# A change to a kernel

A Trainium2 kernel in raw Bass. Each change is traced through the code before it is run; then its result is given, and at the end why.

## The inputs

From the reference program:

~~~python
D_MODEL = 1024
BATCH = 1
SEQ = 512
DEPTH = 1
N_Q_HEADS = 16
N_KV_HEADS = 4
HEAD_DIM = 64
WINDOW = 128
ATTN_BLOCK = WINDOW
SSD_EXPAND = 2
D_INNER = SSD_EXPAND * D_MODEL
SSD_HEAD_DIM = 64
N_SSD_HEADS = D_INNER // SSD_HEAD_DIM
N_SSD_GROUPS = 4
D_STATE = 128
SSD_CONV = 4
CHUNK = 128
D_FF = 2816
FFN_CONV = 3
EPS = 1e-5
NEG = -1e30
Q_DIM = N_Q_HEADS * HEAD_DIM
KV_DIM = N_KV_HEADS * HEAD_DIM
BC_DIM = N_SSD_GROUPS * D_STATE
XBC_DIM = D_INNER + 2 * BC_DIM
IN_SPLITS = (Q_DIM, KV_DIM, KV_DIM, D_INNER, XBC_DIM, N_SSD_HEADS, D_MODEL, D_MODEL)
IN_DIM = sum(IN_SPLITS)
kernel_name = "hybrid_swa_sink_ssd_convffn"
_drawn_inputs = setup_inputs
def setup_inputs(seed: int = 0) -> dict:
    key = jax.random.key(seed)
    ks = jax.random.split(key, 24)
    f32 = jnp.float32
    nrm = lambda k, shape, scale: jax.random.normal(k, shape, f32) * scale
    dt0 = jnp.exp(jax.random.uniform(ks[9], (DEPTH, N_SSD_HEADS), f32,
                                     jnp.log(0.001), jnp.log(0.1)))
    return {
        "x": nrm(ks[0], (BATCH, SEQ, D_MODEL), 1.0),
        "norm1_w": 1.0 + nrm(ks[1], (DEPTH, D_MODEL), 0.02),
        "w_in": nrm(ks[2], (DEPTH, D_MODEL, IN_DIM), D_MODEL ** -0.5),
        "b_gate": nrm(ks[3], (DEPTH, 2 * D_MODEL), 0.02),
        "attn_sinks": nrm(ks[4], (DEPTH, N_Q_HEADS), 0.5),
        "w_attn_o": nrm(ks[5], (DEPTH, Q_DIM, D_MODEL), Q_DIM ** -0.5),
        "ssd_conv_w": nrm(ks[6], (DEPTH, SSD_CONV, XBC_DIM), SSD_CONV ** -0.5),
        "ssd_conv_b": nrm(ks[7], (DEPTH, XBC_DIM), 0.02),
        "dt_bias": dt0 + jnp.log(-jnp.expm1(-dt0)),
        "a_log": jnp.log(jax.random.uniform(ks[10], (DEPTH, N_SSD_HEADS), f32, 1.0, 16.0)),
        "d_skip": 1.0 + nrm(ks[11], (DEPTH, N_SSD_HEADS), 0.02),
        "ssd_norm_w": 1.0 + nrm(ks[12], (DEPTH, D_INNER), 0.02),
        "w_ssd_o": nrm(ks[13], (DEPTH, D_INNER, D_MODEL), D_INNER ** -0.5),
        "w_out": nrm(ks[14], (DEPTH, D_MODEL, D_MODEL), D_MODEL ** -0.5),
        "norm2_w": 1.0 + nrm(ks[15], (DEPTH, D_MODEL), 0.02),
        "w_up": nrm(ks[16], (DEPTH, D_MODEL, 2 * D_FF), D_MODEL ** -0.5),
        "ffn_conv_w": nrm(ks[17], (DEPTH, FFN_CONV, 2 * D_FF), FFN_CONV ** -0.5),
        "ffn_conv_b": nrm(ks[18], (DEPTH, 2 * D_FF), 0.02),
        "w_down": nrm(ks[19], (DEPTH, D_FF, D_MODEL), D_FF ** -0.5),
        "final_norm_w": 1.0 + nrm(ks[20], (D_MODEL,), 0.02),
    }
def setup_inputs(seed=0):
    import zlib
    import numpy as np
    out = dict(_drawn_inputs(seed))
    spreads = {}
    factors = {'norm1_w': 3.161,
     'b_gate': 8.0,
     'attn_sinks': 28.496,
     'ssd_conv_b': 3.838,
     'd_skip': 62.704,
     'ssd_norm_w': 5.556,
     'norm2_w': 4.27,
     'ffn_conv_b': 4.311,
     'final_norm_w': 8.709}
    for name, (base, spread) in spreads.items():
        noise = np.random.default_rng([zlib.crc32(name.encode()), seed]).standard_normal(out[name].shape)
        drawn = base * np.exp(spread * noise) if base else spread * noise
        out[name] = __import__('jax').numpy.asarray(drawn.astype(out[name].dtype))
    for name, factor in factors.items():
        out[name] = (out[name] * factor).astype(out[name].dtype)
    return out
~~~

## The kernel

This version passes the check below. Parts that the changes do not touch are left out, as marked.

~~~python
import concourse.bass as bass
from concourse import mybir
from contextlib import ExitStack
F32 = mybir.dt.float32
F32R = mybir.dt.float32r
I32 = mybir.dt.int32
ALU = mybir.AluOpType
ACT = mybir.ActivationFunctionType
AX = mybir.AxisListType
P = 128
SEQ, D = 512, 1024
NT = SEQ // P
KT = D // P
HQ, HKV, HD = 16, 4, 64
GQ = HQ // HKV
DI = 2 * D
NH, NG, NS = 32, 4, 128
HG = NH // NG
TG = DI // NG // P
XBC = DI + 2 * NG * NS
FF = 2816
FT = FF // P
EPS = 1e-5
NEG = -1e30
# ... lines 25 to 33 left out
CH = 2048
VW = HKV * HD + NH
CHUNKS = [("vd", 0), ("vd", 1), ("k", 0)] + [("q", i) for i in range(4)]
# ... lines 37 to 43 left out
SO_BANK = (0, 2, 4, 0)
# ... lines 45 to 47 left out
AT = {ch: n for n, ch in enumerate(CHUNKS)}
UP0 = AT[("up", 0)]
UP_LOOP = (1, FT // 2 - 1)
def is_loop(kind, i):
    return kind == "up" and UP_LOOP[0] <= i // 2 < UP_LOOP[1]
def opens_loop(kind, i):
    return kind == "up" and i == 2 * UP_LOOP[0]
FORM_B = ("vd", "out", "down")
DONE = {}
_n = 0
# ... lines 58 to 62 left out
VD_ORDER = ((0, 0), (0, 1), (0, 2), (1, 0), (1, 1), (1, 2), (0, 3), (1, 3))
for _k, _ct in enumerate(VD_ORDER):
    DONE[_ct] = _k + 1
DONE[0], DONE[1] = DONE[0, 3], DONE[1, 3]
N1_ORDER = ((0, 0), (1, 0), (0, 1), (2, 0), (1, 1), (2, 1), (3, 0), (3, 1))
N1_AT = {_th: _k + 1 for _k, _th in enumerate(N1_ORDER)}
_c2, _c3 = AT[("out", 2)], AT[("out", 3)]
for _p in range(4):
    DONE[_c2, _p], DONE[_c3, _p] = DONE[_c2 - 1] + 2 * _p + 1, DONE[_c2 - 1] + 2 * _p + 2
DONE[_c2] = DONE[_c2, 3]
N_ATT = NT * HKV
N_SSD = NG * NT
SLOTS = {"PE": 2, "ACT": 3, "DVE": 3, "POOL": 1}
ATT_STAGES = (
    ("PE", "scores", 1), ("PE", "probs_t", 6), ("PE", "values", 8), ("ACT", "own_scores", 1),
    ("ACT", "exponentials", 4), ("ACT", "probabilities", 5), ("ACT", "attended_left", 11), ("ACT", "attended_hi", 12),
    ("DVE", "mask_and_max", 1), ("DVE", "denominators", 4), ("DVE", "probs_t_masked", 8),
    ("DVE", "attended_sum", 11), ("DVE", "attended_lo", 12))
SSD_STAGES = (
    ("PE", "x_and_bc", 1), ("PE", "products", 4), ("ACT", "load_decay", -7),
    ("ACT", "load_start_decay", 4), ("ACT", "bc_out", 1), ("ACT", "start_decay", 5),
    ("ACT", "squares", 7), ("ACT", "clamp_0", -3), ("ACT", "clamp_1", -2), ("ACT", "decay", -1), ("DVE", "x_dt", 2),
    ("DVE", "decayed_cb", 3), ("DVE", "new_state", 5), ("DVE", "gated_y", 5), ("POOL", "mask_cb", 0),
    ("POOL", "x_skip_term", 1), ("POOL", "sum_tiles", 1))
RIDES = {}
def ride(engine, slot, what, n):
    RIDES.setdefault((engine, slot), []).append((n, what))
def first_unit(n):
    if n < N_SSD // 2:
        return 2 * AT[("ga", 0)] + 2.125 * n
    return 2 * AT[("xs", 6)] - 1 + 1.875 * (n - N_SSD // 2)
ATT_AT = (-4.5, -3.25, -2, -0.75, 0.75, 2.5, 4.25, 6, 7.75, 9.25, 11, 12.5, 13.75, 15, 16.25, 17.5)
for _n in range(N_ATT):
    for _e, _w, _v in ATT_STAGES:
        ride(_e, int((2 * AT[("bc", 0)] + ATT_AT[_n]) * SLOTS[_e]) + _v, _w, _n)
for _n in range(N_SSD):
    for _e, _w, _v in SSD_STAGES:
        if _n == 0 and _w == "load_decay":
            _v = -6
        ride(_e, int(first_unit(_n) * SLOTS[_e]) + _v, _w, _n)
for _g in range(NG):
    _n = _g * NT + NT - 1
    _u = int(first_unit(_n)) + 4
    _last = _g == NG - 1
    _u += 0 if _last else 1
    ride("PE", 2 * _u - 1, "sum_features", _n)
    ride("PE", 2 * _u + (3 if _last else 5), "spread_rms", _n)
# ... lines 110 to 120 left out
def rides_at(engine, c, u, slot=0):
    return sorted(RIDES.get((engine, SLOTS[engine] * (2 * c + u) + slot), []),
                  key=lambda r: r[0] if isinstance(r[0], int) else r[0][0] * NT + NT - 1.5)
def att_step(n):
    return 2 * (n // 8) + n % 2, (n % 8) // 2
def hybrid_layer(nc, x, norm1_w, w_in, b_gate, attn_sinks, w_attn_o, ssd_conv_w, ssd_conv_b, dt_bias,
# ... lines 127 to 129 left out
    with ctx:
        base = 16512
        def sb(name, shape, kb, dt=F32):
            return nc.alloc_sbuf_tensor_at(name, shape, dt, offset=base + int(kb * 1024))
# ... lines 134 to 138 left out
        xs = sb("xs", [P, 16, SEQ], 80)
# ... lines 140 to 142 left out
        bc = sb("bc", [P, 2 * NG, SEQ], 144)
# ... lines 144 to 148 left out
        cacc = sb("conv_acc", [P, 2, SEQ], 184)
        cth = sb("conv_tanh", [P, 2, SEQ], 188)
# ... lines 151 to 163 left out
        S = sb("scores", [P, 2, GQ, P], 128)
        Pr = sb("probs", [P, 2, GQ, P], 132)
# ... lines 166 to 192 left out
        ones = sb("ones", [P, P], 192.5)
# ... lines 194 to 209 left out
        PS = ctx.enter_context(nc.psum_tensor("banks", [P, 8, 512], F32))
        NX = XBC // P
        PARAM_SIZES = (5 * NX, 4 * FT + 32, 4 * FT)
        CW = lambda k, t: cwh[:, k * NX + t:k * NX + t + 1]
        CB = lambda t: cwh[:, 4 * NX + t:4 * NX + t + 1]
        bg0 = 4 * FT
        snw = pcol[:, 1, bg0 + 16:bg0 + 32]
        def FW(k, j, f):
            if j:
                return fwh[:, k, bass.ds(f, 1)]
            return pcol[:, 1 + k // 2, bass.ds((k % 2) * 2 * FT + f, 1)]
        ss, sd, rs = small[:, 0:8], small[:, 8:16], small[:, 16:24]
        mx, m_, nm, rsum, es, den, rden = [small[:, 104 + 8 * k:112 + 8 * k].rearrange("p (b j) -> p b j", b=2)
                                           for k in range(7)]
# ... lines 224 to 231 left out
        acs_d = nc.dram_tensor("acs_scratch", [NH, SEQ], F32, kind="Internal").ap()
        mixa_d = nc.dram_tensor("mixa_scratch", [KT, P, SEQ], F32, kind="Internal").ap()
        gs_d = nc.dram_tensor("gs_scratch", [KT, P, SEQ], F32, kind="Internal").ap()
        PARAM_ROWS = [
# ... lines 236 to 247 left out
        def sem(name):
            return ctx.enter_context(nc.semaphore(name))
# ... lines 250 to 254 left out
        w_rounded, w_split = sem("w_rounded"), sem("w_split")
        consts = sem("consts")
        pcols_t, pcols = sem("param_transposed"), sem("params_ready")
        gemm_done = sem("gemm_done")
        n_sq, n_sd, n_rs, n_sc, n_tp, n_hi, n_lo = [sem("n_" + s) for s in (
            "squared", "root", "rstd", "scaled", "transposed", "hi", "lo")]
        n_tab = sem("root_table")
        qk_ready = sem("qk_ready")
        v_ready = sem("v_ready")
        spc, spa, spd, da_ready = sem("softplus_abs"), sem("softplus_exp"), sem("softplus_steps"), sem("da_ready")
        acs_mm, acs_ev, acs_out, acs_tp, acs_nat = [sem("acs_" + s) for s in ("mm", "copied", "stored", "t", "nat")]
        c_acc, c_tap, c_tanh, c_out = [sem("conv_" + s) for s in ("bias", "tap", "tanh", "out")]
        z_tanh, z_out = sem("z_tanh"), sem("z_out")
        g_tanh, ao_out, gs_tanh = sem("ga_tanh"), sem("ao_gated"), sem("gs_tanh")
        ao_sp = [sem(f"ao_spilled{j}") for j in range(2)]
        gs_sp = [sem(f"gs_spilled{j}") for j in range(2)]
        a_sc, a_cur, a_sel, a_max, a_m, a_nm, a_exp, a_es, a_den, a_rd, a_pr = [sem("att_" + s) for s in (
            "scores", "cur", "selected", "max", "m", "negm", "exp", "sink", "den", "rden", "probs")]
        a_df = sem("att_sinkdiff")
        a_left, a_sum = sem("att_left"), sem("att_summed")
        a_tp, a_ptm, a_pv, a_oh, a_ol = [sem("att_" + s) for s in (
            "transposed", "pt_masked", "pv", "hi", "lo")]
        d_ab = [sem(f"ssd_acs_in{i}") for i in range(3)]
        d_e2 = sem("ssd_acs2_in")
        (d_x, d_bc, d_bcs, d_cbm, d_seg, d_exp, d_m, d_e2x, d_dd, d_de, d_cd, d_ddt, d_xc, d_xcd, d_dxs, d_stm,
# ... lines 280 to 295 left out
        def down_tiles(i):
            sizes = (3, 3, 4, 4, 4, 4)
            kc = i % 6
            return sum(sizes[:kc]), sizes[kc]
# ... lines 300 to 302 left out
            def cols(w, k0, nk, c0, nc_):
                return w[k0 * P:(k0 + nk) * P, c0:c0 + nc_].rearrange("(t p) n -> p t n", p=P)
# ... lines 305 to 342 left out
        def tiles_in(c):
            kind, i = CHUNKS[c]
            if kind == "vd":
                return 4, VW
            if kind == "down":
                return down_tiles(i)[1], 512
            return (4, 512) if kind == "out" else (KT, 256)
        def halves(c):
            n, w = tiles_in(c)
            return (0, (n // 2) * w), ((n // 2) * w, n * w)
# ... lines 353 to 358 left out
        def first_pair(it):
            return isinstance(it, int) and it == 0
        def tile_of(buf, f):
            return buf[:, f, :] if isinstance(f, int) else buf[:, bass.ds(f, 1), :].rearrange("p one l -> p (one l)")
        block = ctx.enter_context(nc.Block())
        @block.sync
        def _(eng):
            def load_up(it, j):
                c = UP0 + j
                slot = raw[:, c % 2, :].rearrange("p (t n) -> p t n", t=KT)
                eng.wait_ge(w_split, 4 * it + 2 * (c - 1))
                src = w_up[0][:, bass.ds(256 * it + j * FF, 256)].rearrange("(t p) n -> p t n", p=P)
                eng.dma_start(slot, src).then_inc(w_in_slot[c % 2], 16)
            for c in range(len(CHUNKS)):
                if opens_loop(*CHUNKS[c]):
                    with eng.Fori(*UP_LOOP) as it:
                        for j in range(2):
                            load_up(it, j)
                if is_loop(*CHUNKS[c]):
                    continue
                for t in ((0,), (1, 2, 3))[c] if c < 2 else ():
                    eng.dma_start(xnat[:, t, :], x[0, t * P:(t + 1) * P, :]).then_inc(x_in[t], 16)
                if c >= 2:
                    eng.wait_ge(w_split, 2 * (c - 1))
                for dst, src in chunk_dmas(c):
                    eng.dma_start(dst, src).then_inc(w_in_slot[c % 2], 16)
                if c == 1:
                    for dst, src in PARAM_ROWS:
                        eng.dma_start(dst, src).then_inc(params_in, 16)
                if c == AT[("so", (2, 1))]:
                    eng.wait_ge(gemm_done, DONE[AT[("gs", 3)]])
                    eng.dma_start(h[:, :, :], x[0].rearrange("(t p) n -> p t n", p=P)).then_inc(h_in, 16)
                if c == AT[("out", 3)]:
                    eng.wait_ge(gemm_done, DONE[AT[("so", (3, 1))]])
                    eng.dma_start(n2row[:, :], norm2_w[0].unsqueeze(0).broadcast_to([P, D])).then_inc(n2_in, 16)
                if c == AT[("down", 3)]:
                    eng.wait_ge(gemm_done, DONE[AT[("up", 21)]])
                    eng.dma_start(fnw[:, :], final_norm_w.unsqueeze(0).broadcast_to([P, D])).then_inc(fnw_in, 16)
            for t in range(NT):
                for nh in range(2) if t == NT - 1 else (slice(0, 2),):
                    if t < NT - 1 or nh == 0:
                        eng.wait_ge(f_left, t + 1)
                    if t < NT - 1 or nh == 1:
                        eng.wait_ge(f_right, t + 1)
                    cols = slice(0, D) if t < NT - 1 else slice(nh * 512, nh * 512 + 512)
                    eng.dma_start(out[0, t * P:(t + 1) * P, cols], fo[:, t, cols]).then_inc(f_st, 16)
            eng.wait_ge(f_st, 16 * (NT + 1))
        @block.gpsimd
        def _(eng):
            n = [0]
            def made(ins):
                n[0] += 1
                ins.then_inc(consts, 1)
# ... lines 412 to 426 left out
            for c, (kind, i) in enumerate(CHUNKS):
                if kind == "so" and i[1] == 1:
                    if i[0] == 0:
                        eng.wait_ge(c_out, 24)
                    for j in range(2):
                        f = 2 * i[0] + j
# ... lines 433 to 435 left out
                        else:
                            eng.wait_ge(so_lo, 2 * (i[0] - 1) + j + 1)
                        eng.dma_start(cacc[:, j, :], mixa_d[f]).then_inc(so_in[j], 16)
                        eng.dma_start(cth[:, j, :], gs_d[f]).then_inc(so_in[j], 16)
                for u in range(2):
                    if kind == "ao":
                        eng.wait_ge(ao_out, 2 * i + u + 1)
                        eng.dma_start(mixa_d[2 * i + u], cacc[:, u, :]).then_inc(ao_sp[u], 16)
                    if kind == "gs":
                        eng.wait_ge(gs_tanh, 2 * i + u + 1)
                        eng.dma_start(gs_d[2 * i + u], cth[:, u, :]).then_inc(gs_sp[u], 16)
                    for n, what in rides_at("POOL", c, u):
                        if what == "mask_cb":
                            eng.wait_ge(d_bcs, n + 1)
                            eng.tensor_tensor(bncb[:, P:2 * P], bncb[:, P:2 * P], tri[:, :],
                                              ALU.mult).then_inc(d_cbm, 1)
                        elif what == "x_skip_term":
                            g, cc = n // NT, n % NT
                            eng.wait_ge(d_x, n + 1)
                            eng.wait_ge(pcols, 11)
                            v_ = xs[:, TG * g:TG * g + TG, cc * P:(cc + 1) * P]
                            eng.tensor_tensor(v_, v_, dsk[:, TG * g:TG * g + TG].unsqueeze(2)
                                              .broadcast_to([P, TG, P]), ALU.mult).then_inc(d_dxs, 1)
                        elif what == "sum_tiles":
                            eng.wait_ge(d_sq, n + 1)
                            if n:
                                eng.wait_ge(d_s2, n)
                            eng.tensor_tensor(sq1[:, :], yo[:, 0:2 * P], yo[:, 2 * P:4 * P], ALU.add).then_inc(d_s1, 1)
                            eng.wait_ge(d_s1, n + 1)
                            g, cc = n // NT, n % NT
                            if g:
                                eng.wait_ge(d_sum, g)
                            eng.tensor_tensor(sq2[:, cc, :], sq1[:, 0:P], sq1[:, P:2 * P], ALU.add).then_inc(d_s2, 1)
        @block.scalar
        def _(eng):
            A = nc.scalar
            def split(c, pairs=0):
                eng.wait_ge(w_in_slot[c % 2], 16 * pairs + loads_before[c])
                if c >= 4:
                    eng.wait_ge(gemm_done, 4 * pairs + DONE[c - 2])
                for lo_, hi_ in halves(c):
                    A.activation(whi[:, c % 2, lo_:hi_], raw[:, c % 2, lo_:hi_], ACT.Copy).then_inc(w_rounded, 1)
            def norm_square(t, k, src, scratch, total, root):
                if k:
                    eng.wait_ge(n_sq, k)
                A.activation(scratch, src[:, t, :], ACT.Square, accum_out=total[:, t:t + 1]).then_inc(n_sq, 1)
                eng.wait_ge(n_sq, k + 1)
                A.activation(root[:, t:t + 1], total[:, t:t + 1], ACT.Sqrt, bias=epsc, scale=1.0 / D).then_inc(n_sd, 1)
            def norm_round(t, k, hi):
                for hf in range(2):
                    eng.wait_ge(n_tp, 2 * k + hf + 1)
                    A.activation(hi[:, hf * KT // 2:(hf + 1) * KT // 2, t * P:(t + 1) * P],
                                 PS[:, 4 + 2 * (t % 2) + hf, :].rearrange("p (k l) -> p k l", l=P),
                                 ACT.Copy).then_inc(n_hi, 1)
            def rides(c, u, slot):
                for n, what in rides_at("ACT", c, u, slot):
# ... lines 492 to 498 left out
                    elif what == "own_scores":
                        eng.wait_ge(a_sc, n + 1)
                        if n >= 2:
                            eng.wait_ge(a_exp, GQ * (n - 1))
                        sv = PS[:, 2 + 2 * (n % 2):4 + 2 * (n % 2), :].rearrange("p b (j s) -> p (b j) s", j=2)
                        A.activation(S[:, n % 2, :, :], sv[:, :, P:2 * P], ACT.Copy).then_inc(a_cur, 1)
                    elif what == "exponentials":
                        eng.wait_ge(a_nm, n + 1)
                        if n >= 2:
                            eng.wait_ge(a_tp, n - 1)
                        for j in range(GQ):
                            A.activation(Pr[:, n % 2, j, :], S[:, n % 2, j, :], ACT.Exp, bias=nm[:, n % 2, j:j + 1],
                                         accum_out=rsum[:, n % 2, j:j + 1]).then_inc(a_exp, 1)
                        eng.wait_ge(a_df, n + 1)
                        A.activation(es[:, n % 2, :], es[:, n % 2, :], ACT.Exp).then_inc(a_es, 1)
                    elif what == "attended_left":
                        if n % 2:
                            eng.wait_ge(a_pv, n // 2 + 1)
                            A.activation(att[:, :, :, :].rearrange("p h j q -> p (h j q)"), PS[:, 2, :],
                                         ACT.Copy).then_inc(a_left, 1)
                    elif what == "probabilities":
                        eng.wait_ge(a_rd, n + 1)
                        for j in range(GQ):
                            ins = A.activation(Pr[:, n % 2, j, :], Pr[:, n % 2, j, :], ACT.Identity,
                                               scale=rden[:, n % 2, j:j + 1])
                        ins.then_inc(a_pr, 1)
                    elif what == "attended_hi":
                        if n % 2 == 0:
                            continue
                        g, b = att_step(n)
                        eng.wait_ge(a_sum, n // 2 + 1)
                        A.activation(a_hi[:, (g // 2) * GQ:(g // 2) * GQ + GQ, b * P:(b + 1) * P]
                                     .rearrange("p j (h q) -> p h j q", h=2), att[:, :, :, :],
                                     ACT.Copy).then_inc(a_oh, 1)
                    elif what == "load_decay":
                        g, cc = n // NT, n % NT
                        if n == 0:
                            eng.wait_ge(acs_out, 16)
                            eng.wait_ge(a_ol, N_ATT // 2)
                        if n == 8:
                            eng.wait_ge(gemm_done, DONE[AT[("ao", 3)]])
                        if n >= 3:
                            eng.wait_ge(d_mm, n - 2)
                        rows_ = acs_d[HG * g:HG * g + HG, cc * P:(cc + 1) * P]
                        eng.dma_start(ag_of[n // 8][:, n % 3, :, :],
                                      rows_.unsqueeze(0).broadcast_to([P, HG, P])).then_inc(d_ab[n % 3], 16)
                    elif what in ("clamp_0", "clamp_1"):
                        a_ = ag_of[n // 8][:, n % 3, :, :]
# ... lines 547 to 554 left out
                    elif what == "decay":
                        a_ = ag_of[n // 8][:, n % 3, :, :]
                        eng.wait_ge(d_seg, 2 * (n + 1))
                        A.activation(a_, a_, ACT.Exp, scale=-1.0).then_inc(d_exp, 1)
                    elif what == "load_start_decay":
                        g, cc = n // NT, n % NT
                        if n:
                            eng.wait_ge(d_y, n)
                        for hh in range(2):
                            src = acs_d[HG * g:HG * g + HG, cc * P:(cc + 1) * P].rearrange("(i two) l -> two i l", two=2)[hh]
                            eng.dma_start(e2[hh * HD:(hh + 1) * HD, :, :],
                                          src.unsqueeze(0).broadcast_to([HD, TG, P])).then_inc(d_e2, 16)
                    elif what == "bc_out":
                        eng.wait_ge(d_bc, n + 1)
# ... lines 569 to 580 left out
                    elif what == "group_norm":
                        gg, part = n
                        f = TG * gg + part - 1
                        if part == 0:
                            eng.wait_ge(d_sum, gg + 1)
                            if gg:
                                eng.wait_ge(g_w, TG * gg)
                            A.activation(gsd, PS[:, 7, 0:NT], ACT.Sqrt, bias=epsc, scale=1.0 / (TG * P)).then_inc(g_sd, 1)
                        elif part <= TG:
                            eng.wait_ge(g_w, f + 1)
                            A.activation(y_hi[:, f, :], sz[:, f, :], ACT.Copy).then_inc(g_hi, 1)
            def up_unit(it, j, u):
# ... lines 593 to 595 left out
                if not first_pair(it):
                    eng.wait_ge(u_lo if j else u_mul, 2 * it + (u - 1))
                A.activation(dst, PS[:, b, :], ACT.Identity, bias=FW(3, j, 2 * it + u),
                             scale=FW(2, j, 2 * it + u)).then_inc(u_acc, 1)
                if j:
                    eng.wait_ge(u_tap, 8 * it + 2 * (2 * j + u) + 2)
                    A.activation(cth[:, u, :], ga2[:, u, :], ACT.Tanh).then_inc(u_tanh, 1)
                    eng.wait_ge(u_mul, 2 * it + u + 1)
                    A.activation(tile_of(act_hi, 2 * it + u), ga2[:, u, :], ACT.Copy).then_inc(u_hi, 1)
            eng.dma_start(n1row[N1P:N1P + 1, :], norm1_w[0].unsqueeze(0)).then_inc(n1_in, 16)
            eng.wait_ge(consts, 1)
            A.activation(small[:, 168:169], epsc, ACT.Sqrt).then_inc(n_tab, 1)
            def square_x(t):
                eng.wait_ge(x_in[t], 16)
                norm_square(t, t, xnat, junk[:, :], ss, sd)
            def round_x(t, hf):
                eng.wait_ge(n_tp, 2 * t + hf + 1)
                A.activation(xn_hi[:, hf * KT // 2:(hf + 1) * KT // 2, t * P:(t + 1) * P],
                             PS[:, 4 + 2 * (t % 2) + hf, :].rearrange("p (k l) -> p k l", l=P),
                             ACT.Copy).then_inc(n_hi, 1)
            def round_w(c, hf):
                if hf == 0:
                    eng.wait_ge(w_in_slot[c], loads_before[c])
                lo_, hi_ = halves(c)[hf]
                A.activation(vhi[:, c, lo_:hi_], raw[:, c, lo_:hi_], ACT.Copy).then_inc(w_rounded, 1)
# ... lines 621 to 639 left out
            for c, (kind, i) in enumerate(CHUNKS):
# ... lines 641 to 650 left out
                for u in range(2):
                    rides(c, u, 0)
                    if kind in ("k", "q"):
# ... lines 654 to 656 left out
                        else:
                            A.activation(qT[:, 2 * i + u, :], PS[:, u, :], ACT.Copy,
                                         scale=HD ** -0.5).then_inc(qk_ready, 1)
                    elif kind in ("bc", "xs"):
                        t = 2 * i + u + (16 if kind == "bc" else 0)
                        eng.wait_ge(gemm_done, DONE[c, u])
                        if k_conv == 0:
                            eng.wait_ge(pcols, 11)
                        if kind == "xs" and i == 4:
                            eng.wait_ge(ao_sp[u], 16 * 4)
                        if k_conv >= 2:
                            eng.wait_ge(c_out, k_conv - 1)
                        A.activation(cacc[:, u, :], PS[:, u, :], ACT.Identity, bias=CB(t),
                                     scale=CW(3, t)).then_inc(c_acc, 1)
                        rides(c, u, 1)
                        eng.wait_ge(c_tap, 3 * k_conv + 3)
                        A.activation(cth[:, u, :], cacc[:, u, :], ACT.Tanh).then_inc(c_tanh, 1)
                        k_conv += 1
                    elif kind == "z":
                        eng.wait_ge(gemm_done, DONE[c, u])
                        eng.wait_ge(c_out, k_conv)
                        if k_z >= 2:
                            eng.wait_ge(z_out, k_z - 1)
                        A.activation(cth[:, u, :], PS[:, u, :], ACT.Tanh, scale=0.5).then_inc(z_tanh, 1)
                        k_z += 1
                    elif kind == "ga":
                        eng.wait_ge(gemm_done, DONE[c, u])
                        eng.wait_ge(z_out, k_z)
                        if i:
                            eng.wait_ge(ao_out, 2 * (i - 1) + u + 1)
                        A.activation(cth[:, u, :], PS[:, u, :], ACT.Tanh, scale=0.5,
                                     bias=bgh[:, 2 * i + u:2 * i + u + 1]).then_inc(g_tanh, 1)
                    elif kind == "gs":
                        eng.wait_ge(gemm_done, DONE[c, u])
# ... lines 691 to 693 left out
                        A.activation(cth[:, u, :], PS[:, u, :], ACT.Tanh, scale=0.5,
                                     bias=bgh[:, 8 + 2 * i + u:8 + 2 * i + u + 1]).then_inc(gs_tanh, 1)
                    elif kind == "so" and i[1] == 1:
                        f = 2 * i[0] + u
                        eng.wait_ge(so_a, f + 1)
                        A.activation(mix_hi[:, f, :], cacc[:, u, :], ACT.Copy, scale=0.5).then_inc(so_hi, 1)
                    elif kind == "up":
                        up_unit(i // 2, i % 2, u)
                    if kind not in ("bc", "xs"):
                        rides(c, u, 1)
                    if kind == "vd" and i == 1 and u == 1:
                        eng.wait_ge(params_in, 16 * len(PARAM_ROWS))
                        A.activation(nA[:, :], nA[:, :], ACT.Exp).then_inc(spa, 1)
                        eng.wait_ge(spc, 1)
                        A.activation(sp[0][:, :], sp[0][:, :], ACT.Exp, scale=-1.0).then_inc(spa, 1)
                    rides(c, u, 2)
                if kind == "out" and i == 3:
# ... lines 711 to 726 left out
            for t in range(NT):
# ... lines 728 to 732 left out
                eng.wait_ge(f_sq, NT + t + 1)
                A.activation(fsd[:, t:t + 1], fss[:, t:t + 1], ACT.Sqrt, bias=fhb[:, t:t + 1], scale=1.0 / D).then_inc(f_sd, 1)
                eng.wait_ge(f_rs, t + 1)
                eng.wait_ge(f_pre, t + 1)
                A.activation(fo[:, t, 0:512], fo[:, t, 0:512], ACT.Identity, scale=frs[:, t:t + 1]).then_inc(f_left, 1)
        @block.vector
        def _(eng):
            V = nc.vector
            def bcast(cols, n, width):
                return cols.unsqueeze(2).broadcast_to([P, n, width])
            def split(c, pairs=0):
                for k, (lo_, hi_) in enumerate(halves(c)):
                    eng.wait_ge(w_rounded, 4 * pairs + (2 * c + k + 1))
                    V.tensor_tensor(wlo[:, c % 2, lo_:hi_], raw[:, c % 2, lo_:hi_], f32(whi[:, c % 2, lo_:hi_]),
                                    ALU.subtract).then_inc(w_split, 1)
            def norm_scale(t, k, src, root, inv, dst, row):
                eng.wait_ge(n_sd, k + 1)
                V.reciprocal(inv[:, t:t + 1], root[:, t:t + 1]).then_inc(n_rs, 1)
                eng.wait_ge(n_rs, k + 1)
                if t == 0:
                    eng.wait_ge(n2_in, 16)
                eng.wait_ge(n_tp, 2 * (k - 1))
                V.scalar_tensor_tensor(out=dst[:, t % 2, :], in0=src[:, t, :], scalar=inv[:, t:t + 1], in1=row[:, :],
                                       op0=ALU.mult, op1=ALU.mult).then_inc(n_sc, 1)
            def norm_lo(t, k, hi, lo):
                for hf in range(2):
                    eng.wait_ge(n_hi, 2 * k + hf + 1)
                    part = (slice(0, P), slice(hf * KT // 2, (hf + 1) * KT // 2), slice(t * P, (t + 1) * P))
                    V.tensor_tensor(lo[part], PS[:, 4 + 2 * (t % 2) + hf, :].rearrange("p (k l) -> p k l", l=P),
                                    f32(hi[part]), ALU.subtract).then_inc(n_lo, 1)
            def final_right(t):
                eng.wait_ge(f_rs, t + 1)
                V.scalar_tensor_tensor(out=fo[:, t, 512:D], in0=h[:, t, 512:D], scalar=frs[:, t:t + 1],
                                       in1=fnw[:, 512:D], op0=ALU.mult, op1=ALU.mult).then_inc(f_right, 1)
            n_yo = n_yx = n_stm = 0
            def rides(c, u, slot):
                nonlocal n_yo, n_yx, n_stm
                for n, what in rides_at("DVE", c, u, slot):
# ... lines 771 to 791 left out
                    if what == "cumulated_decay":
# ... lines 793 to 798 left out
                        eng.wait_ge(acs_nat, 3)
                        V.tensor_tensor(ddt, cdec[:, :, :], nacs[:, :, :], ALU.add).then_inc(d_dd, 1)
                    elif what == "end_decays":
                        eng.wait_ge(d_de, 1)
# ... lines 803 to 821 left out
                    elif what == "denominators":
                        k = n % 2
                        eng.wait_ge(a_exp, GQ * (n + 1))
                        eng.wait_ge(a_es, n + 1)
                        V.tensor_tensor(den[:, k, :], rsum[:, k, :], es[:, k, :], ALU.add).then_inc(a_den, 1)
# ... lines 827 to 922 left out
            def scale_x(t, hf):
# ... lines 924 to 934 left out
                V.scalar_tensor_tensor(out=xsc[:, t % 2, cols], in0=xnat[:, t, cols], scalar=rs[:, t:t + 1],
                                       in1=n1all[:, :] if t and hf == 0 else PS[:, 2 + hf, :], op0=ALU.mult, op1=ALU.mult).then_inc(n_sc, 1)
            def rest_of_x(t, hf):
                eng.wait_ge(n_hi, N1_AT[t, hf])
                part = (slice(0, P), slice(hf * KT // 2, (hf + 1) * KT // 2), slice(t * P, (t + 1) * P))
                V.tensor_tensor(xn_lo[part], PS[:, 4 + 2 * (t % 2) + hf, :].rearrange("p (k l) -> p k l", l=P),
                                f32(xn_hi[part]), ALU.subtract).then_inc(n_lo, 1)
            def rest_of_w(c, hf):
                lo_, hi_ = halves(c)[hf]
                eng.wait_ge(w_rounded, 2 * c + hf + 1)
                V.tensor_tensor(vlo[:, c, lo_:hi_], raw[:, c, lo_:hi_], f32(vhi[:, c, lo_:hi_]),
                                ALU.subtract).then_inc(w_split, 1)
# ... lines 947 to 970 left out
            for c, (kind, i) in enumerate(CHUNKS):
# ... lines 972 to 979 left out
                if kind == "vd" and i == 1:
                    for t in range(NT):
# ... lines 982 to 987 left out
                        V.tensor_tensor(dtr[:, t, :], PS[:, t, HKV * HD:VW], dtb[:, :],
                                        ALU.add).then_inc(v_ready, 1)
                elif 1 < c + 1 < len(CHUNKS) and c not in (AT[("out", 3)], AT[("up", 0)]):
                    split(c + 1)
                if kind == "vd" and i == 1:
# ... lines 993 to 1003 left out
                    X = dtr[:, :, :].rearrange("p t h -> p (t h)")
# ... lines 1005 to 1011 left out
                    def chained(ins):
                        nonlocal n_sp
                        n_sp += 1
                        ins.then_inc(spd, 1)
                        eng.wait_ge(spd, n_sp + 1)
# ... lines 1017 to 1030 left out
                if kind == "down" and i == 9:
                    eng.wait_ge(f_sq, NT)
                    V.tensor_scalar(fhb, fhs, 1.0 / D, EPS, ALU.mult, ALU.add).then_inc(f_bias, 1)
                    eng.wait_ge(fnw_in, 16)
                    for t in range(NT):
                        V.tensor_tensor(fo[:, t, 0:512], h[:, t, 0:512], fnw[:, 0:512], ALU.mult).then_inc(f_pre, 1)
                if kind in FORM_B and kind != "vd":
                    add, nh, last = (h_add, i // 2, i % 2 == 1) if kind == "out" else (dn_add, i // 6, i % 6 == 5)
                    if last:
                        for t in range(NT):
# ... lines 1041 to 1043 left out
                            hv = h[:, t, nh * 512:nh * 512 + 512]
                            V.tensor_tensor(hv, hv, PS[:, (4, 0)[nh] + t, :], ALU.add).then_inc(add, 1)
                            if kind == "out" and nh == 1:
                                if t == NT - 1:
# ... lines 1048 to 1063 left out
                for u in range(2):
                    rides(c, u, 0)
                    if kind not in ("bc", "xs"):
                        rides(c, u, 1)
                    b = PS[:, u, :]
                    if kind in ("bc", "xs"):
                        t = 2 * i + u + (16 if kind == "bc" else 0)
                        acc = cacc[:, u, :]
                        eng.wait_ge(c_acc, k_conv + 1)
                        for back in (1, 2, 3):
                            if back > 1:
                                eng.wait_ge(c_tap, 3 * k_conv + back - 1)
                            V.scalar_tensor_tensor(out=acc[:, back:SEQ], in0=b[:, 0:SEQ - back], scalar=CW(3 - back, t),
                                                   in1=acc[:, back:SEQ], op0=ALU.mult, op1=ALU.add).then_inc(c_tap, 1)
                        rides(c, u, 1)
                        eng.wait_ge(c_tanh, k_conv + 1)
                        dst = bc[:, t - 16, :] if kind == "bc" else xs[:, t, :]
                        V.scalar_tensor_tensor(out=dst, in0=cth[:, u, :], scalar=1.0, in1=acc,
                                               op0=ALU.add, op1=ALU.mult).then_inc(c_out, 1)
                        k_conv += 1
                    elif kind == "z":
                        eng.wait_ge(z_tanh, k_z + 1)
                        if k_z == 0:
                            eng.wait_ge(acs_out, 16)
                        V.scalar_tensor_tensor(out=sz[:, 2 * i + u, :], in0=cth[:, u, :], scalar=1.0, in1=b,
                                               op0=ALU.add, op1=ALU.mult).then_inc(z_out, 1)
                        k_z += 1
                    elif kind == "ao":
                        eng.wait_ge(gemm_done, DONE[c, u])
                        eng.wait_ge(g_tanh, 2 * i + u + 1)
                        if i:
                            eng.wait_ge(ao_sp[u], 16 * i)
                        V.scalar_tensor_tensor(out=cacc[:, u, :], in0=cth[:, u, :], scalar=1.0, in1=b,
                                               op0=ALU.add, op1=ALU.mult).then_inc(ao_out, 1)
                    elif kind == "so" and i[1] == 1:
                        f = 2 * i[0] + u
                        eng.wait_ge(gemm_done, DONE[c, u])
                        eng.wait_ge(so_in[u], 32 * (i[0] + 1))
                        V.scalar_tensor_tensor(out=cth[:, u, :], in0=cth[:, u, :], scalar=1.0,
                                               in1=PS[:, SO_BANK[i[0]] + u, :], op0=ALU.add, op1=ALU.mult).then_inc(so_g, 1)
                        eng.wait_ge(so_g, f + 1)
                        V.tensor_tensor(cacc[:, u, :], cacc[:, u, :], cth[:, u, :], ALU.add).then_inc(so_a, 1)
                        eng.wait_ge(so_hi, f + 1)
                        V.scalar_tensor_tensor(out=mix_lo[:, f, :], in0=cacc[:, u, :], scalar=0.5, in1=f32(mix_hi[:, f, :]),
# ... lines 1108 to 1113 left out
        def _(eng):
            T = nc.tensor
            freed_by = {}
            def take(b, sem_, value):
                if b in freed_by:
                    eng.wait_ge(*freed_by[b])
                freed_by[b] = (sem_, value)
            def three(out_, w, m, first, last):
                T.matmul(out_, w[0], m[0], start=first, stop=False)
                T.matmul(out_, w[0], m[1], start=False, stop=False)
                return T.matmul(out_, w[1], m[0], start=False, stop=last)
            def norm_transposes(t, k, src):
                b = 4 + 2 * (t % 2)
                eng.wait_ge(n_sc, NT + k + 1)
                for hf in range(2):
                    take(b + hf, n_lo, 2 * k + hf + 1)
                    for j in range(4):
                        kt = 4 * hf + j
                        ins = T.transpose(PS[:, b + hf, j * P:(j + 1) * P], src[:, t % 2, kt * P:(kt + 1) * P], ident[:, :])
                    ins.then_inc(n_tp, 1)
            def rides(c, u, slot):
                for n, what in rides_at("PE", c, u, slot):
# ... lines 1136 to 1177 left out
                    if what == "probs_t":
                        eng.wait_ge(a_pr, n + 1)
                        take(6, a_ptm, n + 1)
                        for j in range(GQ):
# ... lines 1182 to 1188 left out
                        def part(keys, queries, back, start, stop):
                            for hh in range(2):
                                ks, qs = slice(keys * HD, keys * HD + HD), slice(queries * HD, queries * HD + HD)
                                probs = ptp_of[hh][ks, :, qs] if back else ptc[ks, hh, :, qs]
                                ins = T.matmul(PS[hh * HD:(hh + 1) * HD, (2, 7)[keys],
                                                  queries * GQ * HD:(queries + 1) * GQ * HD]
                                               .rearrange("p (j q) -> p j q", j=GQ),
                                               v[ks, b_ - back, (g + hh) * HD:(g + hh + 1) * HD],
                                               probs, start=start, stop=stop)
                            return ins
# ... lines 1199 to 1211 left out
                    if what == "x_and_bc":
                        eng.wait_ge(c_out, 8 + 4 * (g + 1))
                        take(2, d_xcd, n + 1)
                        for t in range(TG):
# ... lines 1216 to 1270 left out
            def up_unit(it, j, u):
                c = UP0 + j
                eng.wait_ge(u_tap, 8 * it + 2 * (2 * j + u) - 6)
                for kt in range(KT):
                    if u == 0 and kt in (0, KT // 2):
                        eng.wait_ge(w_split, 4 * it + 2 * c + 1 + (kt > 0))
                    w_ = slice(kt * 256 + u * P, kt * 256 + (u + 1) * P)
                    ins = three(PS[:, 2 * j + u, :], (whi[:, c % 2, w_], wlo[:, c % 2, w_]),
                                (hn_hi[:, kt, :], hn_lo[:, kt, :]), kt == 0, kt == KT - 1)
                ins.then_inc(gemm_done, 1)
            def warm(n):
                for _ in range(n):
                    T.matmul(PS[:, 0, 0:P], ones[:, :], ones[:, :], start=True, stop=True)
            def turn_x(t, hf):
                b = 4 + 2 * (t % 2) + hf
                eng.wait_ge(n_sc, 2 * t + hf + 1)
                take(b, n_lo, N1_AT[t, hf])
                for j in range(4):
                    kt = 4 * hf + j
                    ins = T.transpose(PS[:, b, j * P:(j + 1) * P], xsc[:, t % 2, kt * P:(kt + 1) * P], ident[:, :])
                ins.then_inc(n_tp, 1)
            def vd_block(c, t):
                if c == 0:
                    take(t, v_ready, 2 * (t + 1))
                eng.wait_ge(n_lo, N1_AT[t, c])
                tok = slice(t * P, (t + 1) * P)
                for kt in range(4):
                    if t == 0 and kt in (0, 2):
                        eng.wait_ge(w_split, 2 * c + 1 + (kt > 0))
                    cols_ = slice(kt * VW, (kt + 1) * VW)
                    ins = three(PS[:, t, 0:VW], (xn_hi[:, 4 * c + kt, tok], xn_lo[:, 4 * c + kt, tok]),
                                (vhi[:, c, cols_], vlo[:, c, cols_]), c == 0 and kt == 0, c == 1 and kt == 3)
                ins.then_inc(gemm_done, 1)
# ... lines 1304 to 1433 left out
_INS = ["x", "norm1_w", "w_in", "b_gate", "attn_sinks", "w_attn_o", "ssd_conv_w", "ssd_conv_b", "dt_bias",
        "a_log", "d_skip", "ssd_norm_w", "w_ssd_o", "w_out", "norm2_w", "w_up", "ffn_conv_w", "ffn_conv_b",
        "w_down", "final_norm_w"]
def kernel(**inputs):
# ... lines 1438 to 1443 left out
    for name in _INS:
        a = _np.ascontiguousarray(inputs[name])
        arrays[f"in_{name}"] = a
        args.append(nc.dram_tensor(f"in_{name}", a.shape, _mybir.dt.from_np(a.dtype), kind="ExternalInput").ap())
    out = nc.dram_tensor("out_0", (1, SEQ, D), F32, kind="ExternalOutput").ap()
# ... lines 1449 to 1452 left out
~~~

## The check

Each version is built for the chip and then run in the instruction-level simulator with its race detector on. The run must end, and the outputs must be finite and agree with the reference within bounds. A version can fail by a data race, a semaphore race, a deadlock, NaN or inf, wrong values, a read of memory that it has not written, or a refusal by the build. The simulator fills memory that was never written with NaN and refuses most reads of bytes that still belong to an earlier tile.

## Change 1, to the kernel above

~~~diff
--- before.py
+++ after.py
@@ -74,10 +74,10 @@
 N_SSD = NG * NT
 SLOTS = {"PE": 2, "ACT": 3, "DVE": 3, "POOL": 1}
 ATT_STAGES = (
-    ("PE", "scores", 1), ("PE", "probs_t", 6), ("PE", "values", 8), ("ACT", "own_scores", 1),
-    ("ACT", "exponentials", 4), ("ACT", "probabilities", 5), ("ACT", "attended_left", 11), ("ACT", "attended_hi", 12),
-    ("DVE", "mask_and_max", 1), ("DVE", "denominators", 4), ("DVE", "probs_t_masked", 8),
-    ("DVE", "attended_sum", 11), ("DVE", "attended_lo", 12))
+    ("PE", "scores", 1), ("PE", "probs_t", 7), ("PE", "values", 9), ("ACT", "own_scores", 1),
+    ("ACT", "exponentials", 4), ("ACT", "probabilities", 5), ("ACT", "attended_left", 12), ("ACT", "attended_hi", 13),
+    ("DVE", "mask_and_max", 1), ("DVE", "denominators", 4), ("DVE", "probs_t_masked", 9),
+    ("DVE", "attended_sum", 12), ("DVE", "attended_lo", 13))
 SSD_STAGES = (
     ("PE", "x_and_bc", 1), ("PE", "products", 4), ("ACT", "load_decay", -7),
     ("ACT", "load_start_decay", 4), ("ACT", "bc_out", 1), ("ACT", "start_decay", 5),
@@ -91,9 +91,11 @@
     if n < N_SSD // 2:
         return 2 * AT[("ga", 0)] + 2.125 * n
     return 2 * AT[("xs", 6)] - 1 + 1.875 * (n - N_SSD // 2)
-ATT_AT = (-4.5, -3.25, -2, -0.75, 0.75, 2.5, 4.25, 6, 7.75, 9.25, 11, 12.5, 13.75, 15, 16.25, 17.5)
+ATT_AT = (-4.5, -3.25, -2, -0.75, 0.75, 2.25, 4, 5.75, 7.25, 8.75, 10.5, 12, 13.25, 14.5, 15.75, 17)
 for _n in range(N_ATT):
     for _e, _w, _v in ATT_STAGES:
+        if _e == "ACT" and _w == "probabilities":
+            _v += 2 - int((2 * AT[("bc", 0)] + ATT_AT[_n]) * SLOTS[_e]) % 3
         ride(_e, int((2 * AT[("bc", 0)] + ATT_AT[_n]) * SLOTS[_e]) + _v, _w, _n)
 for _n in range(N_SSD):
     for _e, _w, _v in SSD_STAGES:
~~~

### Trace

1. The diff by hunk.
 - ATT_STAGES: PE `probs_t` 6→7 and `values` 8→9; ACT `attended_left` 11→12 and `attended_hi` 12→13; DVE `probs_t_masked` 8→9, `attended_sum` 11→12, `attended_lo` 12→13. These touch banks 2, 6, 7, `att`, and a_tp, a_ptm, a_pv, a_left, a_sum, a_oh, a_ol.
 - ATT_AT: entries 5 to 15 move earlier by 0.25 or 0.5 (n=8, 9 and 10 to 15 by 0.25 to 0.5), which moves the slot bases of those n, n=6 excepted.
 - The new `if` moves ACT `probabilities` to offset 7 - base % 3 (Pr, rden, a_pr).
 No wait, operand or buffer is edited. Only program order on each engine can change, and with it the waits that `take` emits.

2. Bases, relative to B = 2*AT[("bc", 0)], an integer, so B drops out of the rounding.
 - ACT and DVE, floor(3x), n=0..15: -14, -10, -6, -3, 2, 6, 12, 17, 21, 26, 31, 36, 39, 43, 47, 51.
 - PE, floor(2x): -9, -7, -4, -2, 1, 4, 8, 11, 14, 17, 21, 24, 26, 29, 31, 34.

3. `probabilities`: is it ever before its own exponentials or after its own transposes? It lands at base+5 to base+7, after `exponentials` at base+4. For n=0 the base is -14, -14 % 3 = 1, offset 6, slot -8. For n=7, 17 % 3 = 2, offset 5, slot 22. For n=15, offset 7, slot 58, unit 19.33, and PE `probs_t` is at 34+7 = 41, unit 20.5. The wait `eng.wait_ge(a_pr, n + 1)` still guards the read, and slots rise with n, so the count keeps its meaning.

4. Tail of attention: ACT `load_decay` for n=0 waits `a_ol, N_ATT // 2`. Old `attended_lo`(15) was at 52+12 = 64; new is 51+13 = 64. ACT `attended_hi`(15) is also 64 in both. Nothing moves against the SSD stages there.

5. PSUM bank 2 has two users in attention. Scores of even n sit in banks 2 and 3, as `PS[:, 2 + 2 * (n % 2):4 + 2 * (n % 2), :]` in `own_scores` shows. `values` writes `(2, 7)[keys]`, and `attended_left` on odd n reads `PS[:, 2, :]` after `a_pv, n // 2 + 1`. Does the PE order of these users survive?
 - Even scores at base+1: n=0: -8, 2: -3, 4: 2, 6: 9, 8: 15, 10: 22, 12: 27, 14: 32.
 - Odd values at base+9: n=1: 2, 3: 7, 5: 13, 7: 20, 9: 26, 11: 33, 13: 38, 15: 43.
 At slot 2 values(1) and scores(4) meet; the sort by n puts values(1) first, as before. scores(8) at 15 follows values(5) at 13, and scores(12) at 27 follows values(9) at 26. But scores(14) at 32 now precedes values(11) at 33. In the old table both were at 33 (32+1 and 25+8) and the sort put values(11) first. So this pair is inverted.

6. Is the inversion harmless? After it, values(11) must overwrite bank 2 only once the readers of scores(14) have finished. `take` works in traced order: it waits on whatever `freed_by[b]` holds, here the release set by scores(14). The lines holding those two takes are left out; the readers themselves are printed for ACT.
 - ACT: `own_scores`(14) is at 47+1 = 48. `attended_left`(11) is at 36+12 = 48. `rides_at` sorts by n, so attended_left(11) comes first, and it waits `a_pv` >= 6, which is values(11).
 - DVE: `mask_and_max`(14) is at 47+1 = 48 and `attended_sum`(11) at 36+12 = 48, again 11 first. The sum needs the attended values of step 11.
 Thus both engines that read scores(14) stand behind values(11), while values(11) on PE needs bank 2 released by them. The Trainium skill's PSUM page describes ScalarE and VectorE queues as strict FIFO and matmuls as starting and completing in program order, so no engine steps around its wait.

7. Could the old schedule have had the same ring? Old `attended_left`(11) was 37+11 = 48, `own_scores`(14) 48+1 = 49, with values(11) ahead of scores(14) on PE. For bank 2, values(11) needed only scores(12) read, at ACT slot 42 and DVE slot 42. No ring.

8. Could values(11) signal earlier, on an even ride? It reads both `ptc[ks, hh, ...]` halves, and n=11's transposes are at PE 31 with their masking at DVE 45; the waiting side also acts only for odd n. The ride at 33 is the one that raises a_pv to 6. If the hidden take did not wait for scores(14), the failure would be an overwrite race on bank 2 instead, but `take` exists for exactly that release and the block `probs_t` uses it in the same way.

9. Remaining places: banks 4 and 5 belong only to odd scores, bank 6 to `probs_t` (slots rising with n), bank 7 to values, none reordered among themselves. `Pr` reuse waits `a_tp, n - 1`: exponentials(14) at ACT 51 (unit 17) needs probs_t(12) at PE 33 (unit 16.5), and this sits after the ring anyway.

10. Forecast: a ring PE values(11) → reader of scores(14) → ACT attended_left(11) (or the DVE sum) → values(11), certain on every schedule if the take is as its pattern suggests. Expected first failure is a deadlock; a bank 2 race is the distant alternative.

Verdict before the run: it deadlocks (chance of passing: 4 in 100).

### Result

The version deadlocked.

~~~text
DeadlockException: Deadlock detected!
simulate(): machine quiescent with 8 timeline(s) still parked — deadlock:
  Core 0: ACT waits for PE, PE waits for DVE, DVE waits for ACT.
  The program has branches, so an instruction said to be still to come may never run.
  Core 0: ACT is stuck at I-1046 (Activation, kernel.py:519): att_pv (Sem166) is 5 and must be >= 6. PE I-5031 (Matmult, kernel.py:1195) would add 1, but comes 12 instructions after I-5019, where PE is stuck; 2 more instructions would add to it.
  Core 0: PE is stuck at I-5019 (EventSemaphore, just before kernel.py:1195): att_selected (Sem152) is 14 and must be >= 15. DVE I-2717 (CopyPredicated, kernel.py:815) would add 1, but comes 4 instructions after I-2711, where DVE is stuck; 1 more instruction would add to it.
  Core 0: DVE is stuck at I-2711 (TensorTensor, kernel.py:845): att_left (Sem162) is 5 and must be >= 6. ACT I-1046 (Activation, kernel.py:519) would add 1, but ACT is stuck at it; 2 more instructions would add to it.
  Core 0: PL is stuck at I-373 (TensorTensor, kernel.py:452): ssd_b_cb_copied (Sem175) is 0 and must be >= 1. ACT I-1165 (Activation, kernel.py:574) would add 1, but comes 80 instructions after I-1046, where ACT is stuck; 15 more instructions would add to it.
  Core 0: SP is stuck at I-202 (DMACopy, kernel.py:386): w_split (Sem113) is 34 and must be >= 36. DVE I-2762 (TensorTensor, kernel.py:748) would add 1, but comes 29 instructions after I-2711, where DVE is stuck; 103 more instructions would add to i
~~~

## Trying a fix

Steps 5 and 6 found it: ACT waits `att_pv` 6, PE `att_selected` 15, DVE `att_left` 6. `scores`(14) must return behind `values`(11), PE slot 33. Setting ATT_AT[14] to 16 suffices; printed rows for the other even scores keep their order.

~~~diff
--- before.py
+++ after.py
@@ -92,5 +92,5 @@
         return 2 * AT[("ga", 0)] + 2.125 * n
     return 2 * AT[("xs", 6)] - 1 + 1.875 * (n - N_SSD // 2)
-ATT_AT = (-4.5, -3.25, -2, -0.75, 0.75, 2.25, 4, 5.75, 7.25, 8.75, 10.5, 12, 13.25, 14.5, 15.75, 17)
+ATT_AT = (-4.5, -3.25, -2, -0.75, 0.75, 2.25, 4, 5.75, 7.25, 8.75, 10.5, 12, 13.25, 14.5, 16, 17)
 for _n in range(N_ATT):
     for _e, _w, _v in ATT_STAGES:
~~~

For n=14 the PE base becomes 32 and the ACT and DVE base 48. `scores`(14) meets `values`(11) at PE slot 33 and sorts after it; `own_scores` and `mask_and_max` move to 49, after `attended_left`(11) and `attended_sum`(11) at 48. `probabilities`(14) moves to 55, before `probs_t`(14) at PE 39. Tail slots of n=15 stay. The left-out waits and placement of rides around the matmuls remain the risk. Chance of passing: 88 in 100.

The patched version passed the check.

The pass confirms that sending `scores`(14) back behind `values`(11) opens the ring, and the check finds no second fault; the patched version was not run on a chip. The patch cures the fault and gives up the earlier start of n=14. The entry 16 is 0.25 below the old 16.25, but both round to PE base 32 and ACT and DVE base 48, so no stage of n=14 lands in an earlier slot than before the change. The order rests on a tie at PE slot 33, as the pair `values`(1) and `scores`(4) does at slot 2.

## Why change 1 failed

Each engine's waits stand in traced order, as the code and the message show. The Trainium skill's PSUM page gives strict FIFO for ScalarE and VectorE and program order for matmuls, so a chip would hang too. Before the change a tie protected `values`(11) and `scores`(14): both rides fell on PE slot 33, and the sort by n put `values` first. The later offset for `values` removes that margin; the `ATT_AT` shift alone leaves 24+8 = 32, still a tie.

The trace in hindsight. The forecast of a deadlock was right. Steps 5 and 6 decided it and hold.

One detail in step 1 is inexact: "n=8, 9 and 10 to 15 by 0.25 to 0.5". Entries 8 to 15 all move by 0.5, and entries 5 to 7 by 0.25. The slot tables in step 2 recount correctly.

Steps 6, 8 and 10 rested on the left-out bank 2 takes. The message settles that doubt: PE does wait for the selection of n=14, so the result is not an unguarded overwrite of bank 2. Step 7's old slots, 48, 49 and 42, recount correctly. The patched version restores the tie and the sort order of step 5's old table while the new offsets stay.

To carry over. When stage offsets in a software-pipelined schedule change, recompute the slots of every pair of stages that share a PSUM bank or another reused buffer, ties included. Then check whether the release that the later user waits for stands behind that user's own consumers on another in-order engine.
